# A change to a kernel

A Trainium2 kernel in raw Bass. Each change is traced through the code before it is run; then its result is given, and at the end why.

## The inputs

From the reference program:

~~~python
D_MODEL = 1024
BATCH = 1
SEQ = 1024
DEPTH = 1
DEC_BATCH = 8
DEC_SEQ = 8
PAST_LEN = 256
PAGE_SIZE = 128
POOL_WIDTH = D_MODEL // 4
SGU_WIDTH = D_MODEL // 4
ATT_WIDTH = D_MODEL // 2
MIX_WIDTH = POOL_WIDTH + SGU_WIDTH + ATT_WIDTH
POOL_WINDOWS = (2, 4, 8, 16)
POOL_GROUPS = len(POOL_WINDOWS)
POOL_GROUP_DIM = POOL_WIDTH // POOL_GROUPS
POOL_WMAX = max(POOL_WINDOWS)
POOL_BUF = POOL_WMAX - 1
SGU_GROUPS = 4
SGU_GROUP_DIM = SGU_WIDTH // SGU_GROUPS
SGU_CHUNK = 128
N_HEADS = 8
HEAD_DIM = ATT_WIDTH // N_HEADS
N_KV = 2
REP = N_HEADS // N_KV
N_BRANCH = 3
CMP_BLOCK = 32
CMP_HIDDEN = 2 * HEAD_DIM
SEL_BLOCK = 64
CMP_PER_SEL = SEL_BLOCK // CMP_BLOCK
N_SEL = 16
WINDOW = 512
Q_BLOCK = 128
FORCED_SCORE = 1e4
IN_WIDTH = POOL_WIDTH + 2 * SGU_WIDTH + ATT_WIDTH + N_BRANCH * 2 * N_KV * HEAD_DIM + N_HEADS * N_BRANCH
N_BUCKETS = 32
REL_MAX_DIST = 128
N_EXPERTS = 16
N_GROUPS = 4
EXPERTS_PER_GROUP = N_EXPERTS // N_GROUPS
TOP_K = 2
D_EXPERT = 512
LN_EPS = 1e-5
~~~

The reference program's inputs, by name, type and shape:

~~~text
x_prompt: float32 [1, 1024, 1024]
x_sample: float32 [8, 8, 1024]
cache_cmp_kv: float32 [1, 20, 128, 2, 2, 64]
cache_sel_kv: float32 [1, 20, 128, 2, 2, 64]
state_win_kv: float32 [1, 8, 256, 2, 2, 64]
state_pool: float32 [1, 8, 15, 256]
page_table: int32 [8, 2]
c_prompt: float32 [1, 1024]
c_sample: float32 [8, 1024]
w_in: float32 [1, 1024, 2072]
w_out: float32 [1, 1024, 1024]
pool_w: float32 [1, 4, 64, 64]
pool_scale: float32 [1, 256]
sgu_ln_g: float32 [1, 256]
sgu_ln_b: float32 [1, 256]
sgu_w: float32 [1, 4, 128, 128]
sgu_b: float32 [1, 4, 128]
cmp_pe: float32 [1, 2, 32, 64]
cmp_w1: float32 [1, 2, 2048, 128]
cmp_w2: float32 [1, 2, 128, 64]
rel_bias: float32 [32, 8]
w_mod: float32 [1, 1024, 6144]
b_mod: float32 [1, 6144]
ln_g: float32 [1, 2, 1024]
ln_b: float32 [1, 2, 1024]
router_w: float32 [1024, 16]
router_b: float32 [16]
moe_w_gate: float32 [1, 16, 1024, 512]
moe_w_up: float32 [1, 16, 1024, 512]
moe_w_down: float32 [1, 16, 512, 1024]
~~~

## The kernel

This version passes the check below. Parts that the changes do not touch are left out, as marked.

~~~python
import math
from contextlib import ExitStack
import numpy as np
import concourse.bass as bass
from concourse import mybir
F32, F32R, BF16, I32 = mybir.dt.float32, mybir.dt.float32r, mybir.dt.bfloat16, mybir.dt.int32
ALU, ACT, AX = mybir.AluOpType, mybir.ActivationFunctionType, mybir.AxisListType
P = 128
D = 1024
KT = D // P
SEQ, NB, JS = 1024, 8, 8
NS = NB * JS
NP_TILES = SEQ // P
NT = NP_TILES + 1
TOK = SEQ + NS
PAST, PAGE = 256, 128
NPAGE = PAST // PAGE
# ... lines 18 to 20 left out
HD, NKV, REP, NH = 64, 2, 4, 8
# ... lines 22 to 25 left out
IN_W = G0 + 3 * NH
CB, NC_P, NC_S = 32, SEQ // 32, PAST // 32
WIN_TILES = 4
NBUCK = 32
TABW = 1152
NE, DE, MB = 16, 512, 128
# ... lines 32 to 37 left out
W_, MIX_ = 0, KT * IN_W
# ... lines 39 to 41 left out
VS_ = KT_ + 2 * TOK
KVR_ = VS_ + NT * 256
XH_ = KVR_ + 2 * 3 * KVW
S1_ = XH_ + 3 * D
CPH_ = S1_ + 2816
# ... lines 47 to 49 left out
PART = KT * DE
# ... lines 51 to 62 left out
    ident = np.eye(P)
# ... lines 64 to 125 left out
def allocate(c, drop, *tensors):
# ... lines 127 to 129 left out
    return [c.stacks[-1].enter_context(c.nc.sbuf_tensor(name, [P, n], kind)) for name, n, kind in tensors]
# ... lines 131 to 145 left out
def setup(nc, ctx, t):
# ... lines 147 to 149 left out
    c.psum = ctx.enter_context(nc.psum_tensor("psum", [P, 8 * 512], F32))
    c.sem = lambda name: ctx.enter_context(nc.semaphore(name))
    c.early = []
    def early_sem(name):
        c.early.append(nc.alloc_semaphore(name))
        return c.early[-1]
    c.early_sem = early_sem
    def view(off, *dims):
        n = 1
        for d in dims:
            n *= d
        assert off >= L_ or off + n <= L_
        a = c.low[:, off:off + n] if off < L_ else c.high[:, off - L_:off - L_ + n]
        names = "abcd"[:len(dims)]
        if len(dims) == 1:
            return a
        lhs = " ".join(names)
        return a.rearrange(f"p ({lhs}) -> p {lhs}", **{k: d for k, d in zip(names, dims)})
    c.view = view
    c.bank = lambda b, n=512: c.psum[:, b * 512:b * 512 + n]
    keep = c.keep
    c.ident = keep[:, 0:P]
# ... lines 172 to 174 left out
    c.page = ctx.enter_context(nc.sbuf_tensor("page", [1, NB * NPAGE], I32))
# ... lines 176 to 184 left out
    c.tab_d = nc.dram_tensor("tab_d", (NH, P, TABW), F32).ap()
# ... lines 186 to 189 left out
    c.mix = view(MIX_, KT, TOK)
    c.bias = view(L_, NH, D)
    c.qT = view(QT_, 4, TOK)
    c.kT = view(KT_, 2, TOK)
    c.vs = view(VS_, NT, 2, 2, HD)
# ... lines 195 to 226 left out
    src = c.t["w_mod"][0].rearrange("(k p) n -> p k n", p=P)[:, 4 * hh:4 * hh + 4, v * D:(v + 1) * D]
# ... lines 228 to 250 left out
    src = bass.AP(tensor=c.t["b_mod"].tensor, offset=v * D, ap=[[0, 9], [1, D]])
# ... lines 252 to 257 left out
    nc, t, sem = c.nc, c.t, c.early_sem
# ... lines 259 to 374 left out
def block_projection(c):
    nc, t, sem = c.nc, c.t, c.early_sem
# ... lines 377 to 388 left out
     link) = (sem(n) for n in (
         "xT_ready", "h_act", "h_dve", "z_ready", "z_act", "z_dve", "q_done", "q_evac", "kT_ready", "kT_evac",
         "pd_ready", "pd_evac", "po_ready", "po_evac", "sg_ready", "sgo_ready", "so_ready", "so_evac", "vn_ready",
         "st_ready", "sqrt_done", "v_copied", "sg_tmp", "vn_link"))
# ... lines 393 to 397 left out
    with nc.Block() as block:
# ... lines 399 to 616 left out
        def _(dve):
            links = [0]
            def linked(ins):
                links[0] += 1
                ins.then_inc(link, 1)
                dve.wait_ge(link, links[0])
            def h_part(i):
# ... lines 624 to 632 left out
                for k in range(KT):
                    src = c.bank(k // 4)[:, (k % 4) * P:(k % 4) * P + NS].rearrange("p (b j) -> p b j", b=NB)
                    dst = hT[i % 2][:, k, 0:NS].rearrange("p (b j) -> p b j", b=NB)
                    scale = c.modT[:, KT + k, 1:9].unsqueeze(2).to_broadcast([P, NB, JS])
# ... lines 637 to 641 left out
            for i in range(NT + 1):
                last = i - 1
# ... lines 644 to 654 left out
                if i >= 1:
# ... lines 656 to 667 left out
                    bias = c.sgu_b if last < smp else c.sgu_bS
# ... lines 669 to 693 left out
C2_ = KVR_ + 5120
NATW_ = W_ + 12480
def block_compression(c):
    nc, t, sem = c.nc, c.t, c.early_sem
    NPAIR = (SEQ + NB * PAST) // 2
    xcT = c.view(W_, 4, NPAIR)
    w1 = c.view(W_ + 4 * NPAIR, 2, CB // 2, P)
    o = W_ + 4 * NPAIR + 2 * (CB // 2) * P
# ... lines 702 to 704 left out
    pe_n = c.view(o + P, P)
    peT = c.view(o + 2 * P, 2, CB // 2)
    hid = c.view(o + 2 * P + 32, 2, 2, NC_P + NC_S * NB)
    assert o + 2 * P + 32 + 384 <= NATW_
# ... lines 709 to 715 stand in the diff
    nat_in = [sem(f"nat_in{s}") for s in range(3)]
    nt_ps, nt_ev, pe_ps, pe_ev, hid_ps, hid_ev, kc_ps, kc_ev, zeroed = (sem(n) for n in (
        "nt_ps", "nt_ev", "pe_ps", "pe_ev", "hid_ps", "hid_ev", "kc_ps", "kc_ev", "zeroed"))
    c.natw_in, c.gate_done = c.sem("natw_in"), c.sem("gate_done")
    tiles = NPAIR // P
    n_dma = [0, 0, 0]
    need = []
    for n in range(tiles):
        n_dma[n % 3] += 2 if n < 4 else 4
        need.append(16 * n_dma[n % 3])
    with nc.Block() as block:
        @block.sync
        def _(sp):
            sp.dma_start(pe_n[0:32, :], t["cmp_pe"][0].rearrange("s (c q) d -> (s c) (q d)", q=2)).then_inc(pe_in, 16)
            for n in range(tiles):
                if n >= 3:
                    sp.wait_ge(nt_ps, n - 2)
                dst = nat[n % 3]
                if n < 4:
                    src = t["o_cmp_p"][0, 0, n * 256:(n + 1) * 256].rearrange("(p q) s g d -> p q (s g) d", q=2)
                    for q in range(2):
                        sp.dma_start(dst[:, :, q, :], src[:, q]).then_inc(nat_in[n % 3], 16)
                else:
                    b = n - 4
                    for pg in range(NPAGE):
                        at = b * NPAGE + pg
                        page = sp.value_load(c.page[0:1, at:at + 1], min_val=0, max_val=t["cache_cmp_kv"].shape[1] - 1)
                        src = t["cache_cmp_kv"][0, bass.ds(page, 1)].rearrange("n (p q) s g d -> p q (n s g) d", q=2)
                        for q in range(2):
                            sp.dma_start(dst[64 * pg:64 * pg + 64, :, q, :], src[:, q]).then_inc(nat_in[n % 3], 16)
# ... lines 746 to 752 left out
        def _(pe):
# ... lines 754 to 775 left out
            for x in range(4):
                pe.matmul(c.bank(4)[32 * x:32 * x + 32, 0:HD], hid[:, 1, x % 2, 0:NC_P], w2[:, 1, :], start=True, stop=True)
            for g in range(2):
                mm = pe.matmul(c.bank(5)[0:NB * NC_S, HD * g:HD * g + HD], hid[:, 1, g, NC_P:], w2[:, 1, :],
# ... lines 780 to 782 left out
        def _(act):
# ... lines 784 to 786 left out
                               ACT.Gelu_apprx_tanh).then_inc(hid_ev, 1)
            act.activation(c.gates[:, 0:NP_TILES, :].rearrange("p a b -> p (a b)"),
                           c.gates[:, 0:NP_TILES, :].rearrange("p a b -> p (a b)"), ACT.Sigmoid).then_inc(c.gate_done, 1)
            act.activation(c.gates[0:NS, NP_TILES, :], c.gates[0:NS, NP_TILES, :], ACT.Sigmoid).then_inc(c.gate_done, 1)
# ... lines 791 to 797 stand in the diff
            for n in range(tiles):
                dve.wait_ge(nt_ps, n + 1)
                for s in range(2):
                    a = None
                    for g in range(2):
                        a = dve.tensor_tensor(
                            xcT[:, 2 * s + g, n * P:(n + 1) * P].rearrange("p (n c) -> p n c", c=CB // 2),
                            c.bank(n % 2)[:, (2 * s + g) * P:(2 * s + g + 1) * P].rearrange("p (n c) -> p n c", c=CB // 2),
                            peT[:, s, :].unsqueeze(1).to_broadcast([P, 8, CB // 2]), ALU.add)
                a.then_inc(nt_ev, 1)
            dve.wait_ge(kc_ps, 1)
            dve.wait_ge(zeroed, 1)
            dve.tensor_copy(c.kcS, c.bank(6)[:, 0:nblk])
# ... lines 811 to 817 stand in the diff
def block_decode_attention(c):
    nc, t, sem = c.nc, c.t, c.early_sem
    nat_sel = c.view(W_, NB * NPAGE, 256)
    nats = [nat_sel, c.nat_win]
    kTs = [c.view(W_ + 4096 + 2048 * s, NB, PAST) for s in range(2)]
    o = W_ + 8192
# ... lines 824 to 831 left out
    mx = c.view(o, 12); sm = c.view(o + 12, 12); cf = c.view(o + 24, 12); o += 36
    pbuf = [c.view(o + WK * s, WK) for s in range(2)]; o += 2 * WK
    pT = [c.view(o + 3 * P * s, 3, P) for s in range(2)]; o += 6 * P
# ... lines 835 to 843 left out
    with nc.Block() as block:
# ... lines 845 to 851 left out
        def _(pe):
# ... lines 853 to 869 left out
            def keys(br):
# ... lines 871 to 878 left out
            def scores(u):
                br, g, half = units[u]
                if u >= 2:
                    pe.wait_ge(s_ev, u - 1)
                if br == 1:
                    pe.wait_ge(kt_ev, 4)
                if br == 2:
                    pe.wait_ge(kt_ev, 8)
                lo = HD * g
                q = qs[lo:lo + HD, half, :]
                if br == 0:
                    pe.matmul(c.bank(u % 2)[:, 0:NS], q, c.kcS[lo:lo + HD, NC_P:], start=True, stop=True).then_inc(s_ps, 1)
                    return
                for b4 in range(4):
                    pe.matmul(c.bank(u % 2)[32 * b4:32 * b4 + 32, 0:PAST], q[:, 32 * b4:32 * b4 + 32],
                              kTs[br - 1][lo:lo + HD, 4 * half + b4, :], start=True, stop=True)
                pe.matmul(c.bank(u % 2)[:, PAST:WK], q, c.kT[lo:lo + HD, br - 1, SEQ:], start=True, stop=True).then_inc(s_ps, 1)
# ... lines 896 to 905 left out
            def values(u):
                br, g, half = units[u]
                pe.wait_ge(t_ev, u + 1)
                if u >= 2:
                    pe.wait_ge(o_ev, u - 1)
                elif u == 0:
                    pe.wait_ge(g_ev, 1)
                out = c.bank(4 + u % 2)[:, 0:HD]
                if br == 0:
                    pe.matmul(out, pT[u % 2][0:NS, 0, :], c.vcS[0:NS, g, :], start=True, stop=True).then_inc(o_ps, 1)
                    return
                pe.matmul(out, pT[u % 2][0:NS, 2, :], c.vs[0:NS, NP_TILES, br - 1, g, :], start=True, stop=False,
                          skip_group_check=True)
                for b4 in range(4):
                    for pg in range(NPAGE):
                        mm = pe.matmul(out[32 * b4:32 * b4 + 32, :], pT[u % 2][:, pg, 32 * b4:32 * b4 + 32],
                                       nats[br - 1][:, (4 * half + b4) * NPAGE + pg, P + HD * g:P + HD * g + HD],
                                       start=False, stop=(pg == NPAGE - 1), skip_group_check=True)
                mm.then_inc(o_ps, 1)
# ... lines 925 to 940 left out
        def _(act):
            for u, (br, g, half) in enumerate(units):
                w = NS if br == 0 else WK
                act.wait_ge(s_ev, u + 1)
                act.activation(pbuf[u % 2][:, 0:w], pbuf[u % 2][:, 0:w], ACT.Exp, bias=mx[:, u:u + 1], scale=-1.0,
                               accum_out=sm[:, u:u + 1]).then_inc(e_ev, 1)
        @block.vector
        def _(dve):
            links = [0]
            def linked(ins):
                links[0] += 1
                ins.then_inc(link, 1)
                dve.wait_ge(link, links[0])
# ... lines 954 to 959 left out
            for g in range(2):
                dve.wait_ge(bs_ps, g + 1)
                for half in range(2):
                    dve.tensor_copy(bS[:, g, half, 0:PAST], c.bank(6 + g)[:, 0:PAST])
                    for dst, at in ((bS[:, g, half, PAST:], PAST), (bC[:, g, half, :], 272)):
                        dst = dst.rearrange("p (b j) -> p b j", b=NB)
                        src = c.bank(6 + g)[:, at:at + JS].unsqueeze(1).to_broadcast([P, NB, JS])
# ... lines 967 to 974 left out
            for n in range(8):
                dve.wait_ge(kt_ps, n + 1)
                dst = kTs[1 - n // 4][:, :, :].rearrange("p b s -> p (b s)")[:, (n % 4) * 512:(n % 4) * 512 + 512]
                dve.tensor_copy(dst, c.bank(2 + n % 2)).then_inc(kt_ev, 1)
            def soft(u):
                br, g, half = units[u]
                w = NS if br == 0 else WK
                dve.wait_ge(s_ps, u + 1)
                if u >= 2:
                    dve.wait_ge(t_ps, u - 1)
                bias = bC if br == 0 else bS
                dve.tensor_tensor_reduce(pbuf[u % 2][:, 0:w], c.bank(u % 2)[:, 0:w], bias[:, g, half, :], -1.0, 3e38,
                                         ALU.add, ALU.min, mx[:, u:u + 1]).then_inc(s_ev, 1)
            def turned(u):
                dve.wait_ge(t_ps, u + 1)
                if u >= 2:
                    dve.wait_ge(o_ps, u - 1)
                if units[u][0] == 0:
                    dve.tensor_copy(pT[u % 2][0:NS, 0, :], c.bank(2 + u % 2)[0:NS, 0:P]).then_inc(t_ev, 1)
                else:
                    dve.tensor_copy(pT[u % 2][:, 0:2, :], c.bank(2 + u % 2)[:, 0:256].rearrange("p (a b) -> p a b", a=2))
                    dve.tensor_copy(pT[u % 2][0:NS, 2, :], c.bank(2 + u % 2)[0:NS, 256:384]).then_inc(t_ev, 1)
            def gather(u):
# ... lines 998 to 1008 left out
                a.then_inc(o_ev, 1)
                dve.wait_ge(o_ev, u + 1)
            n = len(units)
            for s in range(n + 2):
                if s < n:
                    soft(s)
                if 1 <= s <= n:
                    turned(s - 1)
# ... lines 1017 to 1019 left out
                a = dve.tensor_copy(acc2[:, :, :, d, :].rearrange("p g h d -> p (g h) d"),
                                    acc.rearrange("p g h d -> p (g h) d"))
            a.then_inc(a2_ev, 1)
            for g in range(2):
# ... lines 1024 to 1199 stand in the diff
            links = [0]
            def linked(ins):
# ... lines 1202 to 1280 stand in the diff
    return bass.AP(tensor=c.mod_d.tensor, offset=6 * D + v * D, ap=[[6 * D, NB], [0, JS], [1, D]])
def block_output(c):
    nc, t, sem = c.nc, c.t, c.sem
    o = W_ + KT * D
# ... lines 1285 to 1287 left out
    assert o + 8 * D + 24 <= MIX_
# ... lines 1289 to 1299 left out
    (o_ps, o_ev, st_ready, sq, nrm, x1_a, x1_ready, h2_ready, t_ps, t_act, t_dve, r_ps, r_ev, link, rs_done) = (
        sem(n) for n in ("oo_ps", "oo_ev", "o_st", "o_sq", "o_nrm", "x1_a", "x1_ready", "h2_ready", "ot_ps", "ot_act",
                         "ot_dve", "r_ps", "r_ev", "o_link", "rs_done"))
    wo_hi, wo_lo, mix_hi, mix_lo = (sem(n) for n in ("wo_hi", "wo_lo", "mix_hi", "mix_lo"))
    smp = NP_TILES
    with nc.Block() as block:
        @block.sync
        def _(sp):
            sp.dma_start(rw, t["router_w"].rearrange("(k p) e -> p k e", p=P)).then_inc(r_in, 16)
            sp.dma_start(c.rb, row_broadcast(t["router_b"], 0, NE)).then_inc(r_in, 16)
            for v, dst in ((2, g1), (4, sc2), (3, sh2)):
                sp.dma_start(dst, row_broadcast(c.mod_d, v * D, D)).then_inc(vec_in, 16)
            def load_x(i):
                T = tile_rows(i)
                src = t["x_prompt"][0, i * P:(i + 1) * P, :] if i < smp else t["x_sample"].rearrange("b j d -> (b j) d")
# ... lines 1315 to 1333 left out
        def _(pe):
# ... lines 1335 to 1348 left out
            def route(i):
# ... lines 1350 to 1359 left out
                pe.wait_ge(t_act, i + 1)
                pe.wait_ge(t_dve, i + 1)
# ... lines 1362 to 1372 left out
        def _(act):
            def part(i):
# ... lines 1375 to 1378 left out
                act.activation(x1[i % 2][0:T, :], t0[0:T, :], ACT.Identity, bias=nmr[0:T, :], scale=rstd[0:T, :]).then_inc(nrm, 1)
            def turned(i):
                T = tile_rows(i)
                act.wait_ge(t_ps, i + 1)
                if i >= 1:
                    act.wait_ge(r_ps, i)
                act.copy(h2T[:, 0:4, 0:T], c.bank(4).rearrange("p (k q) -> p k q", k=4)[:, :, 0:T]).then_inc(t_act, 1)
            def high_parts(i):
                T = tile_rows(i)
                if i >= 2:
# ... lines 1389 to 1395 stand in the diff
            for i in range(NT + 2):
                if i >= 2:
                    turned(i - 2)
                if i < NT:
# ... lines 1400 to 1403 left out
        def _(pool):
            pool.wait_ge(ln_in, 32)
            for i in range(NT):
                T = tile_rows(i)
                pool.wait_ge(nrm, i + 1)
                pool.tensor_tensor(x1[i % 2][0:T, :], x1[i % 2][0:T, :], lng[0:T, :], ALU.mult).then_inc(x1_a, 1)
# ... lines 1410 to 1413 left out
        def _(dve):
            links = [0]
            def linked(ins):
                links[0] += 1
                ins.then_inc(link, 1)
                dve.wait_ge(link, links[0])
# ... lines 1420 to 1450 left out
            def turned(i):
                T = tile_rows(i)
                dve.wait_ge(t_ps, i + 1)
                if i >= 1:
                    dve.wait_ge(r_ps, i)
                dve.tensor_copy(h2T[:, 4:8, 0:T], c.bank(5).rearrange("p (k q) -> p k q", k=4)[:, :, 0:T]).then_inc(t_dve, 1)
# ... lines 1457 to 1484 left out
    nc, t, sem = c.nc, c.t, c.sem
# ... lines 1486 to 1493 left out
    strict, key16, key4, limits, before, slot_n, tok_id, place_n = (
        new(*d) for d in ((P,), (NE,), (4,), (8,), (NE, NE), (MAX_SLOTS + 1,), (NT,), (P,)))
    consts = c.scratch[:, 0:off[0]]
    s, grp, y, y2, tmp, oh1, oh2, m, dest = (new(NT, NE) for _ in range(9))
# ... lines 1498 to 1505 left out
    sg, cnt_ready, cnt_ps, dest_ready, ids_ps, tab_ready, link = (
        sem(n) for n in ("sig_ready", "cnt_ready", "cnt_ps", "dest_ready", "ids_ps", "tab_ready", "r_link"))
# ... lines 1508 to 1518 left out
            def linked(ins):
                links[0] += 1
                ins.then_inc(link, 1)
                dve.wait_ge(link, links[0])
# ... lines 1523 to 1615 left out
    for (p, nk, n), name in zip(PARTS, ("moe_w_gate", "moe_w_up", "moe_w_down")):
# ... lines 1617 to 1619 left out
        src = c.t[name][0, e].rearrange("(k p) f -> p k f", p=P) if isinstance(e, int) else \
            c.t[name][0, bass.ds(e, 1)].rearrange("a (k p) f -> p (a k) f", p=P)
        dst = c.raw[:, PART * p:PART * (p + 1)].rearrange("p (k f) -> p k f", k=nk)
        sp.dma_start(dst, src).then_inc(c.raw_in[p], 16)
def block_experts(c):
    nc, t, sem = c.nc, c.t, c.sem
# ... lines 1626 to 1631 left out
        sem(n) for n in ("xb_in", "x8_ps", "x8_hi", "x8_lo", "gate8_done", "up8_done", "down8_done", "silu8", "a_ready",
                         "a_ps", "a_hi", "a_lo", "y_act", "y_dve", "y_out", "id_set", "fetches", "fill_out", "filled"))
# ... lines 1634 to 1833 left out
    nc, t, sem = c.nc, c.t, c.sem
# ... lines 1835 to 1848 left out
    b_done, d_done, y_sum, g2_done, a_done, st_ready, sq, rs_done, n_done, g_done, link = (
        sem(n) for n in ("b9_done", "d9_done", "y9_sum", "g29_done", "a9_done", "s9_ready", "s9_sq", "s9_rs", "n9_done", "g9_done", "l9"))
# ... lines 1851 to 1905 left out
            def linked(ins):
                links[0] += 1
                ins.then_inc(link, 1)
                dve.wait_ge(link, links[0])
# ... lines 1910 to 2003 left out
~~~

## The check

Each version is built for the chip and then run in the instruction-level simulator with its race detector on. The run must end, and the outputs must be finite and agree with the reference within bounds. A version can fail by a data race, a semaphore race, a deadlock, NaN or inf, wrong values, a read of memory that it has not written, or a refusal by the build. The simulator fills memory that was never written with NaN and refuses most reads of bytes that still belong to an earlier tile. The race detector takes semaphore waits and drains, with what follows from them, as order. Queue order serves between TensorE's matmuls and transposes, except in the row-tile case below; on another engine it does not order a compute instruction's write after an earlier compute instruction's read, whatever the distance. It also counts as data races, when nothing orders them, two engines on one PSUM bank and 32-partition quadrant, reads included; two matmuls from different row tiles of one tiling mode into one bank and quadrant; and two Pool instructions in which different Q7 cores both read or both write the same 16 partitions, the cores being counted from each operand's start partition. A wait on an engine's compute instruction covers its earlier compute instructions. Most reads of SBUF or PSUM bytes last written under another tensor's name are refused, padding included.

## Change 1, to the kernel above

~~~diff
--- before.py
+++ after.py
@@ -709,7 +709,7 @@
     nblk = NC_P + NC_S * NB
     c.kcS = c.view(C2_, nblk)
     c.kc_bd = c.view(C2_ + 96, 2, NC_P)
-    c.vc_bd = c.view(C2_ + 160, 4, HD)
+    c.vc2 = c.view(C2_ + 160, 2, P)
     c.vcS = c.view(C2_ + 416, 2, HD)
     c.nat_win = c.view(NATW_, NB * NPAGE, 256)
     cw_in, pe_in = sem("cw_in"), sem("pe_in")
@@ -791,7 +791,7 @@
         @block.vector
         def _(dve):
             dve.memset(c.kc_bd, 0.0)
-            dve.memset(c.vc_bd, 0.0).then_inc(zeroed, 1)
+            dve.memset(c.vc2, 0.0).then_inc(zeroed, 1)
             dve.wait_ge(pe_ps, 1)
             dve.tensor_copy(peT, c.bank(7)[:, 0:32].rearrange("p (s c) -> p s c", s=2)).then_inc(pe_ev, 1)
             dve.wait_ge(pe_ev, 1)
@@ -811,7 +811,8 @@
             for g in range(2):
                 dve.tensor_copy(c.kc_bd[HD * g:HD * g + HD, g, :], c.bank(6)[HD * g:HD * g + HD, 0:NC_P])
             for x in range(4):
-                dve.tensor_copy(c.vc_bd[32 * x:32 * x + 32, x, :], c.bank(4)[32 * x:32 * x + 32, 0:HD])
+                at = HD * (x % 2)
+                dve.tensor_copy(c.vc2[32 * x:32 * x + 32, x // 2, at:at + HD], c.bank(4)[32 * x:32 * x + 32, 0:HD])
             dve.tensor_copy(c.vcS[0:NB * NC_S, :, :], c.bank(5)[0:NB * NC_S, 0:P].rearrange("p (g d) -> p g d", g=2))\
                 .then_inc(kc_ev, 1)
             dve.wait_ge(kc_ev, 1)
@@ -1024,176 +1025,219 @@
                 for half in range(2):
                     dve.wait_ge(f_ps, 2 * g + half + 1)
                 for r in range(REP):
-                    h = REP * g + r
-                    lo = HD * (h % 2)
+                    lo = HD * g
                     src = c.bank(6 + g)[lo:lo + HD, 0:256].rearrange("p (b r j) -> p b r j", b=NB, r=REP)[:, :, r, :]
-                    dve.tensor_copy(c.mix[lo:lo + HD, 4 + h // 2, SEQ:].rearrange("p (b j) -> p b j", b=NB), src).then_inc(f_ev, 1)
+                    dve.tensor_copy(c.mix[lo:lo + HD, 4 + r, SEQ:].rearrange("p (b j) -> p b j", b=NB), src).then_inc(f_ev, 1)
             dve.wait_ge(f_ev, 8)
 def retire_early_semaphores(c):
     c.nc.clear_and_free_semaphores(c.early)
     c.nc.all_engine_barrier()
 def block_prompt_attention(c):
     nc, t, sem = c.nc, c.t, c.sem
-    NU = 16 * NP_TILES
+    NPAIR = 8 * NP_TILES
     c.w_out = c.view(W_, KT, D)
-    kz = c.view(W_ + KT * D, 2, NKV, SEQ)
-    pb = [c.view(KVR_ + D * s, D) for s in range(3)]
-    pT = [c.view(KVR_ + D * (3 + s), KT, P) for s in range(2)]
+    o = W_ + KT * D
+    pb = [c.view(o + 2 * D * s, 2, D) for s in range(3)]
+    o += 6 * D
+    bias_w = c.view(o, NH, P)
+    cf_wide = [c.view(o + D + 512 * s, NH, HD) for s in range(2)]
+    assert o + 2 * D <= W_ + KT * IN_W
+    pT = [c.view(KVR_ + 2 * D * s, 2, KT, P) for s in range(2)]
     o = C2_ + 544
-    oa = c.view(o, NH, HD)
-    pc, pcT, tmp = c.view(o + 512, NH, NC_P), c.view(o + 768, 2, P), c.view(o + 1024, NH, HD)
+    cfT = [c.view(o + 512 * s, 512) for s in range(2)]
+    pc, pcT = c.view(o + 1024, NH, NC_P), c.view(o + 1280, 2, P)
     o += 1536
-    mx, sm, cf = c.view(o, 3), c.view(o + 4, 16), c.view(o + 20, NH)
-    cm, cs = c.view(o + 28, NH), c.view(o + 36, NH)
-    assert o + 44 <= C2_ + 2304
+    mx, sm, cf = c.view(o, 6), c.view(o + 6, 16), [c.view(o + 22 + NH * s, NH) for s in range(2)]
+    cm, cs = c.view(o + 38, NH), c.view(o + 46, NH)
+    assert o + 54 <= C2_ + 2304
     edge_f = c.view(CPH_ + 1072, P)
-    edge = c.view(CPH_ + 1200, HD).bitcast(BF16)
-    ident_b = c.view(CPH_ + 1264, HD).bitcast(BF16)
-    (s_ps, s_ev, e_ev, t_ps, t_dve, t_act, v_ps, o_ev, cs_ps, cs_ev, ce_ev, cn_ev, co_ps, co_ev, edge_set,
-     link, zero_set) = (sem(n) for n in ("ps_ps", "ps_ev", "pexp_ev", "pt_ps", "pt_dve", "pt_act", "pv_ps", "po_ev", "cs_ps", "cs_ev",
-                               "ce_ev", "cn_ev", "co_ps", "co_ev", "edge_set", "p_link", "pc_zero"))
-    c.w_out_in, kz_done = sem("w_out_in"), sem("kz_done")
-    def unit(s):
-        i, br, slot = s // 16, s % 16 // 8, s % 8
+    (s_ps, s_ev, e_ev, t_ps, r_dve, r_act, v_ps, o_ev, cs_ev, ce_ev, cn_ev, cf_ev, wide, window_set, link, zero_set) = (
+        sem(n) for n in ("ps_ps", "ps_ev", "pexp_ev", "pt_ps", "pr_dve", "pr_act", "pv_ps", "po_ev", "cs_ev", "ce_ev",
+                         "cn_ev", "cf_ev", "cf_wide", "window_set", "p_link", "pc_zero"))
+    c.w_out_in = c.sem("w_out_in")
+    def pair(p):
+        i, br, j = p // 8, p % 8 // 4, p % 4
         k0 = max(0, i - WIN_TILES) if br else 0
-        return i, br, slot // 2, slot % 2, k0, i + 1 - k0
-    turns, number = [], {}
-    for s in range(NU + 2):
-        if 0 <= s - 2 < NU:
-            turns.append(("unit", s - 2))
-        if s < NU and s % 16 == 6 and s >= 16:
-            turns.append(("result", s // 16 - 1))
-        if s < NU and s % 16 == 8:
-            turns.append(("compressed", s // 16))
-    turns.append(("result", NP_TILES - 1))
-    for n, what in enumerate(turns):
-        number[what] = n
-    def by_act(what):
-        return what[0] == "unit" and unit(what[1])[5] > 4
-    act_before = [sum(by_act(w) for w in turns[:n]) for n in range(len(turns) + 1)]
+        return i, br, j, k0, i + 1 - k0
+    def pieces(p):
+        i, br, j, k0, nk = pair(p)
+        if nk <= 4:
+            return ((0, nk),)
+        return ((0, nk - 4), (nk - 4, 4))
+    first_piece = [sum(len(pieces(n)) for n in range(p)) for p in range(NPAIR + 1)]
+    number, by_act = {}, []
+    def turn_number(what, on_act):
+        number[what] = len(by_act)
+        by_act.append(on_act)
+    for p in range(NPAIR + 4):
+        if 0 <= p - 2 < NPAIR:
+            for g in range(2):
+                for n in range((pair(p - 2)[4] + 3) // 4):
+                    turn_number(("pair", p - 2, g, n), n == 0)
+        if p < NPAIR and p % 8 == 1:
+            turn_number(("c_scores", p // 8), False)
+        if p < NPAIR and p % 8 == 3:
+            turn_number(("c_turn", p // 8), False)
+        if p < NPAIR and p % 8 == 4:
+            turn_number(("c_values", p // 8), True)
+        if 0 <= p - 3 < NPAIR and (p - 3) % 4 == 3:
+            turn_number(("scale", (p - 3) // 4), True)
+    act_upto = [sum(by_act[:n]) for n in range(len(by_act) + 1)]
+    dve_upto = [n - act_upto[n] for n in range(len(by_act) + 1)]
+    def turn_bank(what):
+        return c.bank(4 + number[what] % 2)
+    def last_turn(p):
+        return number["pair", p, 1, (pair(p)[4] + 3) // 4 - 1]
     with nc.Block() as block:
         @block.sync
         def _(sp):
-            sp.dma_start(c.w_out, t["w_out"][0].rearrange("(k p) n -> p k n", p=P)).then_inc(c.w_out_in, 16)
+            rows = t["w_out"][0]
+            sp.dma_start(c.w_out[:, 0:4, :], rows[0:512].rearrange("(k p) n -> p k n", p=P)).then_inc(c.w_out_in, 16)
+            for g in range(NKV):
+                src = rows[512 + 256 * g:768 + 256 * g].rearrange("(j d) n -> d j n", d=HD)
+                sp.dma_start(c.w_out[HD * g:HD * g + HD, 4:8, :], src).then_inc(c.w_out_in, 16)
         @block.tensor
         def _(pe):
             def bank_free(what):
-                n = number[what]
-                if n:
-                    pe.wait_ge(t_dve, n)
-                    if act_before[n]:
-                        pe.wait_ge(t_act, act_before[n])
-            def scores(s):
-                i, br, j, g, k0, nk = unit(s)
-                if s >= 2:
-                    pe.wait_ge(s_ev, s - 1)
-                if s % 16 == 0:
-                    pe.wait_ge(kz_done, 4 * (i + 1))
-                base = (s % 2) * 1024
-                edge_here = br == 1 and i >= WIN_TILES
-                for c0 in range(0, nk * P, 512):
-                    w = min(512, nk * P - c0)
-                    masked = edge_here and c0 == 0
-                    mm = pe.matmul(c.psum[:, base + c0:base + c0 + w], c.qT[:, j, i * P:(i + 1) * P],
-                                   kz[:, br, g, k0 * P + c0:k0 * P + c0 + w], start=True, stop=not masked)
-                    if masked:
-                        if s == 16 * WIN_TILES + 8:
-                            pe.wait_ge(edge_set, 2)
-                        mm = pe.matmul(c.psum[:, base:base + P], ident_b, edge, start=False, stop=True)
+                n = number[what] - 2
+                if n < 0:
+                    return
+                if by_act[n]:
+                    pe.wait_ge(r_act, act_upto[n + 1])
+                else:
+                    pe.wait_ge(r_dve, dve_upto[n + 1])
+            def scores(p, m):
+                i, br, j, k0, nk = pair(p)
+                at, n = pieces(p)[m]
+                q = first_piece[p] + m
+                if q >= 2:
+                    pe.wait_ge(s_ev, 2 * (q - 1))
+                for g in range(2):
+                    rows = slice(HD * g, HD * g + HD)
+                    keys = slice((k0 + at) * P, (k0 + at + n) * P)
+                    mm = pe.matmul(c.bank(2 * g + q % 2)[:, 0:n * P], c.qT[rows, j, i * P:(i + 1) * P], c.kT[rows, br, keys],
+                                   start=True, stop=True)
                 mm.then_inc(s_ps, 1)
-            def turn(s):
-                nk = unit(s)[5]
-                pe.wait_ge(e_ev, s + 1)
-                bank_free(("unit", s))
+            def turn(p, g, n):
+                what = ("pair", p, g, n)
+                if n == 0:
+                    pe.wait_ge(e_ev, 2 * p + g + 1)
+                bank_free(what)
+                for k in range(4 * n, min(4 * n + 4, pair(p)[4])):
+                    mm = pe.transpose(turn_bank(what)[:, (k - 4 * n) * P:(k - 4 * n + 1) * P], pb[p % 3][:, g, k * P:(k + 1) * P], c.ident)
+                mm.then_inc(t_ps, 1)
+            def values(p):
+                i, br, j, k0, nk = pair(p)
+                last = last_turn(p) + 1
+                pe.wait_ge(r_act, act_upto[last])
+                if nk > 4:
+                    pe.wait_ge(r_dve, dve_upto[last])
+                if j == 0 and i >= 1:
+                    pe.wait_ge(o_ev, 2 * (i - 1) + br + 1)
                 for k in range(nk):
-                    mm = pe.transpose(c.psum[:, 2048 + k * P:2048 + (k + 1) * P], pb[s % 3][:, k * P:(k + 1) * P], c.ident)
-                mm.then_inc(t_ps, 1)
-            def values(s):
-                i, br, j, g, k0, nk = unit(s)
-                pe.wait_ge(t_dve, number["unit", s] + 1)
-                if nk > 4:
-                    pe.wait_ge(t_act, act_before[number["unit", s] + 1])
-                if s % 8 == 0:
-                    if br == 0 and i >= 1:
-                        pe.wait_ge(o_ev, 2 * i - 1)
-                    if br == 1:
-                        pe.wait_ge(co_ev, i + 1)
-                slot = s % 8
-                for k in range(nk):
-                    mm = pe.matmul(c.bank(6 + br)[:, slot * HD:(slot + 1) * HD], pT[s % 2][:, k, :], c.vs[:, k0 + k, br, g, :],
-                                   start=(k == 0), stop=(k == nk - 1))
+                    for g in range(2):
+                        mm = pe.matmul(c.bank(6 + br)[HD * g:HD * g + HD, j * P:(j + 1) * P], c.vs[:, k0 + k, br, g, :],
+                                       pT[p % 2][:, g, k, :], start=(k == 0), stop=(k == nk - 1))
                 mm.then_inc(v_ps, 1)
             def compressed_scores(i):
-                if i >= 1:
-                    pe.wait_ge(o_ev, 2 * i)
+                what = ("c_scores", i)
+                bank_free(what)
                 for j in range(REP):
-                    mm = pe.matmul(c.bank(7)[:, 64 * j:64 * j + 64], c.qT[:, j, i * P:(i + 1) * P],
+                    mm = pe.matmul(turn_bank(what)[:, 64 * j:64 * j + 64], c.qT[:, j, i * P:(i + 1) * P],
                                    c.kc_bd.rearrange("p g n -> p (g n)"), start=True, stop=True)
-                mm.then_inc(cs_ps, 1)
+                mm.then_inc(t_ps, 1)
             def compressed_turn(i):
+                what = ("c_turn", i)
                 pe.wait_ge(cn_ev, i + 1)
-                bank_free(("compressed", i))
+                bank_free(what)
                 flat = pc.rearrange("p h n -> p (h n)")
                 for m in range(2):
-                    mm = pe.transpose(c.bank(4)[:, m * P:(m + 1) * P], flat[:, m * P:(m + 1) * P], c.ident)
+                    mm = pe.transpose(turn_bank(what)[:, m * P:(m + 1) * P], flat[:, m * P:(m + 1) * P], c.ident)
                 mm.then_inc(t_ps, 1)
             def compressed_values(i):
-                pe.wait_ge(t_dve, number["compressed", i] + 1)
-                for m in range(2):
-                    mm = pe.matmul(c.bank(7)[:, 256 * m:256 * m + 256], pcT[:, m, :], c.vc_bd.rearrange("p x d -> p (x d)"),
-                                   start=True, stop=True)
-                mm.then_inc(co_ps, 1)
-            def result_turn(i):
-                pe.wait_ge(o_ev, 2 * i + 2)
-                bank_free(("result", i))
-                flat = oa.rearrange("p h d -> p (h d)")
+                what = ("c_values", i)
+                pe.wait_ge(r_dve, dve_upto[number["c_turn", i] + 1])
+                bank_free(what)
+                for j in range(REP):
+                    mm = pe.matmul(turn_bank(what)[:, j * P:(j + 1) * P], c.vc2[:, j % 2, :], pcT[:, j // 2, :], start=True, stop=True)
+                mm.then_inc(t_ps, 1)
+            def scale_turn(b):
+                what = ("scale", b)
+                pe.wait_ge(wide, b + 1)
+                bank_free(what)
+                flat = cf_wide[b % 2].rearrange("p h d -> p (h d)")
                 for m in range(4):
-                    mm = pe.transpose(c.bank(4)[:, m * P:(m + 1) * P], flat[:, m * P:(m + 1) * P], c.ident)
+                    mm = pe.transpose(turn_bank(what)[:, m * P:(m + 1) * P], flat[:, m * P:(m + 1) * P], c.ident)
                 mm.then_inc(t_ps, 1)
-            for s in range(NU + 3):
-                i, r = s // 16, s % 16
-                if 0 <= s - 2 < NU:
-                    turn(s - 2)
-                if s < NU:
-                    scores(s)
-                    if r == 5:
-                        compressed_scores(i)
-                    if r == 6 and i >= 1:
-                        result_turn(i - 1)
-                    if r == 8:
-                        compressed_turn(i)
-                    if r == 9:
-                        compressed_values(i)
-                if s >= 3:
-                    values(s - 3)
-            result_turn(NP_TILES - 1)
+            for p in range(NPAIR + 4):
+                n_turn = (pair(p - 2)[4] + 3) // 4 if 0 <= p - 2 < NPAIR else 0
+                n_piece = len(pieces(p)) if p < NPAIR else 0
+                if n_turn:
+                    turn(p - 2, 0, 0)
+                if n_piece:
+                    scores(p, 0)
+                if n_turn == 2:
+                    turn(p - 2, 0, 1)
+                if n_turn:
+                    turn(p - 2, 1, 0)
+                if n_piece == 2:
+                    scores(p, 1)
+                if n_turn == 2:
+                    turn(p - 2, 1, 1)
+                if p < NPAIR and p % 8 == 1:
+                    compressed_scores(p // 8)
+                if p < NPAIR and p % 8 == 3:
+                    compressed_turn(p // 8)
+                if p < NPAIR and p % 8 == 4:
+                    compressed_values(p // 8)
+                if 0 <= p - 3 < NPAIR:
+                    values(p - 3)
+                    if (p - 3) % 4 == 3:
+                        scale_turn((p - 3) // 4)
         @block.gpsimd
         def _(pool):
-            for i in range(NP_TILES):
-                tile = slice(i * P, (i + 1) * P)
-                for g in range(NKV):
-                    own, other = slice(HD * g, HD * g + HD), slice(HD - HD * g, 2 * HD - HD * g)
-                    pool.memset(kz[other, :, g, tile], 0.0).then_inc(kz_done, 1)
-                    pool.tensor_copy(kz[own, :, g, tile], c.kT[own, :, tile]).then_inc(kz_done, 1)
+            pool.tensor_tensor(bias_w, c.bias[:, :, 384:512], edge_f.unsqueeze(1).to_broadcast([P, NH, P]), ALU.add).then_inc(window_set, 1)
+            for b in range(2 * NP_TILES):
+                pool.wait_ge(cf_ev, b + 1)
+                if b >= 2:
+                    pool.wait_ge(t_ps, number["scale", b - 2] + 1)
+                pool.tensor_copy(cf_wide[b % 2], cf[b % 2].unsqueeze(2).to_broadcast([P, NH, HD])).then_inc(wide, 1)
         @block.scalar
         def _(act):
-            for s in range(NU + 2):
-                if s >= 2 and by_act(("unit", s - 2)):
-                    u = s - 2
-                    nk = unit(u)[5]
-                    act.wait_ge(t_ps, number["unit", u] + 1)
-                    act.wait_ge(v_ps, u - 1)
-                    act.copy(pT[u % 2][:, 4:nk, :].rearrange("p k q -> p (k q)"), c.bank(5)[:, 0:(nk - 4) * P]).then_inc(t_act, 1)
-                if s < NU:
-                    i, br, j, g, k0, nk = unit(s)
-                    act.wait_ge(s_ev, s + 1)
-                    if i >= 1:
-                        act.wait_ge(o_ev, 2 * (i - 1) + br + 1)
-                    act.activation(pb[s % 3][:, 0:nk * P], pb[s % 3][:, 0:nk * P], ACT.Exp, bias=mx[:, s % 3:s % 3 + 1],
-                                   scale=-1.0, accum_out=sm[:, s % 16:s % 16 + 1]).then_inc(e_ev, 1)
-                if s < NU and s % 16 == 5:
-                    n = 4 * (s // 16 + 1)
-                    act.wait_ge(cs_ev, s // 16 + 1)
+            for p in range(NPAIR + 4):
+                if p >= 7 and p % 4 == 3:
+                    b = (p - 7) // 4
+                    what = ("scale", b)
+                    act.wait_ge(t_ps, number[what] + 1)
+                    if b >= 2:
+                        act.wait_ge(o_ev, b - 1)
+                    act.copy(cfT[b % 2], turn_bank(what)).then_inc(r_act, 1)
+                if 0 <= p - 2 < NPAIR:
+                    nk = pair(p - 2)[4]
+                    n = min(4, nk)
+                    if p >= 4:
+                        act.wait_ge(v_ps, p - 3)
+                    for g in range(2):
+                        what = ("pair", p - 2, g, 0)
+                        act.wait_ge(t_ps, number[what] + 1)
+                        act.copy(pT[p % 2][:, g, 0:n, :].rearrange("p k q -> p (k q)"), turn_bank(what)[:, 0:n * P]).then_inc(r_act, 1)
+                if p < NPAIR and p % 8 == 5:
+                    what = ("c_values", p // 8)
+                    act.wait_ge(t_ps, number[what] + 1)
+                    act.copy(c.mix[:, 4:8, p // 8 * P:(p // 8 + 1) * P], turn_bank(what).rearrange("p (j q) -> p j q", j=REP)).then_inc(r_act, 1)
+                if p < NPAIR:
+                    i, br, j, k0, nk = pair(p)
+                    if j == 0 and i >= 1:
+                        act.wait_ge(cf_ev, 2 * (i - 1) + br + 1)
+                    for g in range(2):
+                        act.wait_ge(s_ev, 2 * (first_piece[p + 1] - 1) + g + 1)
+                        x = pb[p % 3][:, g, 0:nk * P]
+                        slot = 8 * br + 2 * j + g
+                        at = 2 * (p % 3) + g
+                        act.activation(x, x, ACT.Exp, bias=mx[:, at:at + 1], scale=-1.0, accum_out=sm[:, slot:slot + 1]).then_inc(e_ev, 1)
+                if p < NPAIR and p % 8 == 1:
+                    n = 4 * (p // 8 + 1)
+                    act.wait_ge(cs_ev, p // 8 + 1)
                     act.activation(pc[:, :, 0:n], pc[:, :, 0:n], ACT.Exp).then_inc(ce_ev, 1)
         @block.vector
         def _(dve):
@@ -1202,79 +1246,95 @@
                 links[0] += 1
                 ins.then_inc(link, 1)
                 dve.wait_ge(link, links[0])
-            def soft(s):
-                i, br, j, g, k0, nk = unit(s)
-                w = nk * P
-                dve.wait_ge(s_ps, s + 1)
-                if s >= 3:
-                    dve.wait_ge(t_ps, number["unit", s - 3] + 1)
-                dve.tensor_tensor_reduce(pb[s % 3][:, 0:w], c.psum[:, (s % 2) * 1024:(s % 2) * 1024 + w],
-                                         c.bias[:, 4 * g + j, D - w:D], -1.0, 3e38, ALU.add, ALU.min,
-                                         mx[:, s % 3:s % 3 + 1]).then_inc(s_ev, 1)
-            def turned(what, dst, src):
+            def soft(p, m):
+                i, br, j, k0, nk = pair(p)
+                at, n = pieces(p)[m]
+                q = first_piece[p] + m
+                dve.wait_ge(s_ps, q + 1)
+                if p >= 3 and m == 0:
+                    dve.wait_ge(t_ps, last_turn(p - 3) + 1)
+                masked = br == 1 and i >= WIN_TILES and at == 0
+                if masked and p == 8 * WIN_TILES + 4:
+                    dve.wait_ge(window_set, 1)
+                for g in range(2):
+                    h = 4 * g + j
+                    k = D - (nk - at) * P
+                    bias = bias_w[:, h, :] if masked else c.bias[:, h, k:k + n * P]
+                    least = mx[:, 2 * (p % 3) + g:2 * (p % 3) + g + 1]
+                    if m:
+                        dve.wait_ge(s_ev, 2 * q + g - 1)
+                    dve.tensor_tensor_reduce(pb[p % 3][:, g, at * P:(at + n) * P], c.bank(2 * g + q % 2)[:, 0:n * P], bias, -1.0,
+                                             least if m else 3e38, ALU.add, ALU.min, least).then_inc(s_ev, 1)
+            def turned(p, g):
+                what = ("pair", p, g, 1)
+                n = pair(p)[4] - 4
                 dve.wait_ge(t_ps, number[what] + 1)
-                dve.tensor_copy(dst, src).then_inc(t_dve, 1)
+                if p >= 2 and g == 0:
+                    dve.wait_ge(v_ps, p - 1)
+                dve.tensor_copy(pT[p % 2][:, g, 4:4 + n, :], turn_bank(what)[:, 0:n * P].rearrange("p (k q) -> p k q", k=n)).then_inc(r_dve, 1)
             def weighted(out, sums, i, br):
                 linked(dve.tensor_scalar(out, sums, 1e-30, None, ALU.max))
                 linked(dve.reciprocal(out, out))
                 gate = c.gates[:, i, :].rearrange("p (g j r) -> p j g r", g=2, j=4)[:, :, :, br]
-                linked(dve.tensor_tensor(out.rearrange("p (j g) -> p j g", g=2), out.rearrange("p (j g) -> p j g", g=2), gate, ALU.mult))
-            def branch_result(i, br):
-                weighted(cf, sm[:, 8 * br:8 * br + 8], i, 1 + br)
-                dve.wait_ge(v_ps, 16 * i + 8 * br + 8)
-                linked(dve.tensor_tensor(tmp, c.bank(6 + br).rearrange("p (h d) -> p h d", d=HD),
-                                         cf.unsqueeze(2).to_broadcast([P, NH, HD]), ALU.mult))
-                if br == 0:
-                    dve.wait_ge(co_ev, i + 1)
-                o = oa.rearrange("p (g j) d -> p j g d", g=2)
-                dve.tensor_tensor(o, o, tmp.rearrange("p (j g) d -> p j g d", g=2), ALU.add).then_inc(o_ev, 1)
-                dve.wait_ge(o_ev, 2 * i + br + 1)
+                return dve.tensor_tensor(out.rearrange("p (j g) -> p j g", g=2), out.rearrange("p (j g) -> p j g", g=2), gate, ALU.mult)
+            def branch_scale(b):
+                i, br = b // 2, b % 2
+                dve.wait_ge(e_ev, 8 * (b + 1))
+                weighted(cf[br], sm[:, 8 * br:8 * br + 8], i, 1 + br).then_inc(cf_ev, 1)
+            def branch_result(b):
+                i, br = b // 2, b % 2
+                dve.wait_ge(r_act, act_upto[number["scale", b] + 1])
+                dve.wait_ge(v_ps, 4 * b + 4)
+                linked(dve.tensor_tensor(cfT[br], c.bank(6 + br), cfT[br], ALU.mult))
+                if br == 1:
+                    dve.wait_ge(o_ev, b)
+                out = c.mix[:, 4:8, i * P:(i + 1) * P]
+                dve.tensor_tensor(out, out, cfT[br].rearrange("p (j q) -> p j q", j=REP), ALU.add).then_inc(o_ev, 1)
             def compressed_soft(i):
                 n = 4 * (i + 1)
                 x0 = 927 - P * i
-                dve.wait_ge(cs_ps, i + 1)
-                if i >= 1:
-                    dve.wait_ge(t_ps, number["compressed", i - 1] + 1)
+                what = ("c_scores", i)
+                dve.wait_ge(t_ps, number[what] + 1)
                 view = pc[:, :, 0:n].rearrange("p (j g) n -> p j g n", g=2)
-                linked(dve.tensor_tensor(view, c.bank(7)[:, 0:256].rearrange("p (j g n) -> p j g n", j=4, g=2)[:, :, :, 0:n],
-                                         c.bias[:, :, x0:x0 + 32 * (n - 1) + 1:32].rearrange("p (g j) n -> p j g n", g=2), ALU.add))
+                dve.tensor_tensor(view, turn_bank(what)[:, 0:256].rearrange("p (j g n) -> p j g n", j=4, g=2)[:, :, :, 0:n],
+                                  c.bias[:, :, x0:x0 + 32 * (n - 1) + 1:32].rearrange("p (g j) n -> p j g n", g=2), ALU.add).then_inc(r_dve, 1)
+                dve.wait_ge(r_dve, dve_upto[number[what] + 1])
                 linked(dve.tensor_reduce(cm, pc[:, :, 0:n], AX.X, ALU.max))
                 linked(dve.tensor_scalar(cm, cm, -1e29, None, ALU.max))
                 dve.tensor_tensor(pc[:, :, 0:n], pc[:, :, 0:n], cm.unsqueeze(2).to_broadcast([P, NH, n]), ALU.subtract).then_inc(cs_ev, 1)
+            def compressed_weights(i):
+                n = 4 * (i + 1)
                 dve.wait_ge(ce_ev, i + 1)
                 linked(dve.tensor_reduce(cs, pc[:, :, 0:n], AX.X, ALU.add))
-                weighted(cs, cs, i, 0)
+                linked(weighted(cs, cs, i, 0))
                 dve.tensor_tensor(pc[:, :, 0:n], pc[:, :, 0:n], cs.unsqueeze(2).to_broadcast([P, NH, n]), ALU.mult).then_inc(cn_ev, 1)
             dve.memset(pc, 0.0).then_inc(zero_set, 1)
-            dve.tensor_copy(edge, edge_f).then_inc(edge_set, 1)
-            dve.tensor_copy(ident_b, c.ident).then_inc(edge_set, 1)
             dve.wait_ge(zero_set, 1)
-            for s in range(NU + 3):
-                i, r = s // 16, s % 16
-                if 0 <= s - 2 < NU:
-                    u = s - 2
-                    n = min(4, unit(u)[5])
-                    if u >= 2:
-                        dve.wait_ge(v_ps, u - 1)
-                    turned(("unit", u), pT[u % 2][:, 0:n, :], c.bank(4)[:, 0:n * P].rearrange("p (k q) -> p k q", k=n))
-                if s < NU:
-                    soft(s)
-                    if r == 5:
-                        compressed_soft(i)
-                    if r == 6 and i >= 1:
-                        turned(("result", i - 1), c.mix[:, 4:8, (i - 1) * P:i * P], c.bank(4).rearrange("p (m q) -> p m q", m=4))
-                    if r == 8:
-                        turned(("compressed", i), pcT, c.bank(4)[:, 0:256].rearrange("p (m q) -> p m q", m=2))
-                    if r == 9:
-                        dve.wait_ge(co_ps, i + 1)
-                        if i >= 1:
-                            dve.wait_ge(t_ps, number["result", i - 1] + 1)
-                        dve.tensor_copy(oa.rearrange("p (g j) d -> p j g d", g=2),
-                                        c.bank(7).rearrange("p (j g d) -> p j g d", j=4, g=2)).then_inc(co_ev, 1)
-                if s >= 3 and (s - 3) % 8 == 7:
-                    branch_result((s - 3) // 16, (s - 3) % 16 // 8)
-            turned(("result", NP_TILES - 1), c.mix[:, 4:8, SEQ - P:SEQ], c.bank(4).rearrange("p (m q) -> p m q", m=4))
-            dve.wait_ge(t_dve, len(turns))
+            for p in range(NPAIR + 4):
+                i, r = p // 8, p % 8
+                n_piece = len(pieces(p)) if p < NPAIR else 0
+                two = 0 <= p - 2 < NPAIR and pair(p - 2)[4] > 4
+                if n_piece:
+                    soft(p, 0)
+                if two:
+                    turned(p - 2, 0)
+                if n_piece == 2:
+                    soft(p, 1)
+                if two:
+                    turned(p - 2, 1)
+                if p < NPAIR and r == 1:
+                    compressed_soft(i)
+                if p < NPAIR and r == 2:
+                    compressed_weights(i)
+                if p < NPAIR and r == 3:
+                    what = ("c_turn", i)
+                    dve.wait_ge(t_ps, number[what] + 1)
+                    dve.tensor_copy(pcT, turn_bank(what)[:, 0:256].rearrange("p (m q) -> p m q", m=2)).then_inc(r_dve, 1)
+                if p >= 4 and p % 4 == 0 and p <= NPAIR:
+                    branch_scale(p // 4 - 1)
+                if p >= 7 and p % 4 == 3:
+                    branch_result((p - 7) // 4)
+            dve.wait_ge(o_ev, 2 * NP_TILES)
 def row_broadcast(ap, offset, n, rows=P):
     return bass.AP(tensor=ap.tensor, offset=offset, ap=[[0, rows], [1, n]])
 def sample_rows(c, v):
@@ -1389,7 +1449,7 @@
                     act.wait_ge(o_ps, i - 1)
                 act.copy(mixed[i % 2][0][:, :, 0:T], c.mix[:, :, i * P:i * P + T]).then_inc(mix_hi, 1)
             high_parts(0)
-            act.wait_ge(c.w_out_in, 16)
+            act.wait_ge(c.w_out_in, 48)
             for k in range(KT):
                 act.copy(wo[0][:, k, :], c.w_out[:, k, :]).then_inc(wo_hi, 1)
             high_parts(1)
~~~

### Trace

1. The diff, hunk by hunk.
- Compression views: `vc_bd` (4×64) becomes `vc2` (2×128), the same 256 columns at C2_+160; the memset and four copies follow.
- Decode: the final copies go to partitions `HD*g`, mix column `4 + r`.
- Prompt attention: works on pairs, with new `pb`, `bias_w`, `cf_wide`, `pT`, `cfT`, `mx`, `cf`. Score banks are 0-3, turn banks 4/5 by `number % 2`, value banks 6/7. Drain semaphores are `r_act` and `r_dve`, and turn completion is `t_ps`.
- `w_out` is loaded by three DMAs, rows permuted; the output block now waits for 48.
- Pool builds `bias_w` and `cf_wide`; ACT drains first turns, c_values and scale; DVE drains second turns, c_scores and c_turn.

2. `vc2`. Copy x writes rows 32x, slot x//2, columns 64*(x%2). In `pcT`, head pair j, group g sits in half j//2, row 32*(2*(j%2)+g). So x = 2*(j%2)+g, slot j%2, columns 64g. The matmul `c.vc2[:, j % 2, :]` by `pcT[:, j // 2, :]` yields partition 64g+d, and zeros elsewhere mask the other heads. This agrees.

3. `w_out`. Rows 512+256g+64j+d go to partition 64g+d, k=4+j. Mix has the same layout in the prompt part and, with r for j, in the decode part. Three increments of 16 give 48. The old source rows covered both partition halves of banks 6+g, by h%2; the lines producing both are largely left out, and nothing printed contradicts the read.

4. Space. `pT` takes 4096 of the 5120 columns between KVR_ and C2_. `cfT` takes 1024, `pc` 256 and `pcT` 256, which makes 1536. This fits, and the asserts cover the rest.

5. Score banks. Group g uses bank 2g+q%2, with row tile 0 for g=0 and row tile 64 for g=1, so different row tiles never share a bank. `s_ev >= 2*(q-1)` covers both reads of piece q-2. Pieces for nk=5 are (0,1),(1,4). The running minimum for m=1 waits for 2q+g-1, exactly piece q-1's increment for that g. The masked piece uses bias columns 384:512, which equals D-5*128.

6. Value banks. g=0 and g=1 write partitions 0-63 and 64-127, so their interleaved groups lie in different quadrants. The Trainium skill's PSUM page makes the cleared zero region bank by quadrant, so the two starts do not clear each other. Each j finishes before the next begins, and data of earlier j stay.

7. Turn numbering at the start, by the numbering loop:
- p=1: c_scores 0 (DVE).
- p=2: pair 0 → 1, 2.
- p=3: pair 1 → 3, 4; c_turn 5 (DVE).
- p=4: pair 2 → 6, 7; c_values 8 (ACT).
- p=5: pair 3 → 9, 10.
- p=6: pair 4 → 11, 12; scale 13.

The PE loop issues in this order, so `t_ps` counts are right. The question is whether ACT drains in this order too, since `act_upto` assumes it.

8. ACT order. Scale b is turned at p=4b+6 and drained first at p=4b+7, in order. c_values i is numbered in trip 8i+4. ACT drains it under `p % 8 == 5`, after the pair copies of that trip. In trip 5 ACT therefore drains 9, 10, 8, whereas the count assumes 8, 9, 10.

9. Effect at i=0. Turn 10 calls `bank_free`: n=8, by_act true, `r_act >= act_upto[9]` = 7 (turns 1,2,3,4,6,7,8). Real increments before trip 5 are six, and the copy of turn 9 makes the seventh. PE thus transposes turn 10 into bank 4 while c_values 8 is undrained. Is that a race? ACT's copy of turn 10 waits for `t_ps >= 11` and comes before its c_values read, so the read is ordered after the overwrite. Turn 12 waits for `act_upto[11]` = 9, reached only after the c_values copy. All is ordered, but columns 0:128 of the compressed result are replaced by pair 3's transposed probabilities: finite wrong numbers. i=1 to 3 run likewise, with one turn per group.

10. i=4, trip p=37. `turn(35, ...)` has i=4, br=0, nk=5, so two turns per group. Let c_values 4 be N, with A ACT turns before it. The numbers are g0n0=N+1 (ACT), g0n1=N+2 (DVE), g1n0=N+3 (ACT), g1n1=N+4 (DVE).
- PE issues N+1, since n=N-1 (pair 34's DVE turn) is drained by DVE.
- ACT copies N+1: `r_act` = A+1.
- PE at N+2: n=N, needs `act_upto[N+1]` = A+1, passes and overwrites c_values.
- PE at N+3: n=N+1, needs `act_upto[N+2]` = A+2, and blocks at A+1.
- ACT's next instruction is the g=1 copy of pair 35, waiting for `t_ps >= N+4`, the completion of N+3.

The g=1 copy, whose increment would raise `r_act` to A+2, is held by that wait, and the c_values copy, which the count A+2 includes, stands behind it. DVE never increments `r_act`. PE waits for ACT and ACT waits for PE: a closed cycle on any schedule.

11. Could something stop earlier, in trips 0 to 36?
- `pT`: ACT waits `v_ps >= p-3`, the end of pair p-4, and buffer parity matches.
- `pb` and `mx`: DVE waits for the last turn of p-3, which follows both Exps.
- `sm`: ACT waits for `cf_ev` before reusing slots. `branch_scale(b)` waits `e_ev` 8(b+1), all eight Exps of the branch.
- `cf`: `branch_scale(b+2)` follows `branch_result(b)`, which waits for scale b and, through it, Pool's read.
- `cfT`: ACT waits `o_ev >= b-1`, so result b-2 is done.
- mix: `branch_result(0)` waits `r_act >= act_upto[14]`, reached only by scale 0's copy, after the c_values copy.
- `pcT`: its rewrite waits for the next c_turn, after c_values on PE.

Each of these closes. Every drain semaphore has a single incrementing engine, so no semaphore race shows.

12. Weighing. The wrong compressed values of step 9 would only be seen in outputs. The cycle at p=37 is certain and prevents the run from ending, so the forecast is a hang. The main uncertainty is the unseen builder handling of a pointer initial value in `tensor_tensor_reduce`.

Verdict before the run: it deadlocks (chance of passing: 2 in 100).

### Result

The version deadlocked.

~~~text
DeadlockException: Deadlock detected!
simulate(): machine quiescent with 29 timeline(s) still parked — deadlock:
  core 0 I-4207: parked on SemWait { wait: SyncWait { sync_type: semaphore, id: 127, ant_name: Some("pr_act"), wait_mode: sem_ge_imm, wait_value: Some(84), wait_reg: None }, receive_overhead_ns: 29 }
  core 0 I-5405: parked on SemWait { wait: SyncWait { sync_type: semaphore, id: 133, ant_name: Some("cf_ev"), wait_mode: sem_ge_imm, wait_value: Some(10), wait_reg: None }, receive_overhead_ns: 8 }
  core 0 I-5800: parked on SemWait { wait: SyncWait { sync_type: semaphore, id: 125, ant_name: Some("pt_ps"), wait_mode: sem_ge_imm, wait_value: Some(102), wait_reg: None }, receive_overhead_ns: 8 }
[cut]
~~~

## Trying a fix

Step 10 found it. With A = 82 and N = 98, `pr_act` 84 is PE's wait for A+2 before turn N+3, and `pt_ps` 102 is ACT's wait for N+4. `cf_ev` 10 is Pool waiting behind them. ACT must drain `c_values` in trip `p % 8 == 4`, where it is numbered.

~~~diff
--- before.py
+++ after.py
@@ -1222,5 +1222,5 @@
                         act.wait_ge(t_ps, number[what] + 1)
                         act.copy(pT[p % 2][:, g, 0:n, :].rearrange("p k q -> p (k q)"), turn_bank(what)[:, 0:n * P]).then_inc(r_act, 1)
-                if p < NPAIR and p % 8 == 5:
+                if p < NPAIR and p % 8 == 4:
                     what = ("c_values", p // 8)
                     act.wait_ge(t_ps, number[what] + 1)
~~~

ACT now drains 6, 7, 8 and then 9, 10, which is the numbered order, so `act_upto` is right for `c_values` and its bank is not reused early. The new wait stands before Exp of pair 8i+4, while PE reaches `compressed_values` needing only Exps of earlier pairs, so no new cycle appears. The mix columns are still written before `branch_result` adds. What remains is a hidden fault after trip 37 or in the decode rows fed by left-out lines. Chance of passing: 88 in 100.

The patched version passed the check.

The pass confirms that the deadlock is gone and that the outputs agree with the reference; the patched version was not run on a chip. The patch cures the fault, and adds no wait. ACT's Exps of pair 8i+4 now stand behind the compressed values copy. The head of trip 8i+5, before the pair copies, would keep the counted order too.

## Why change 1 failed

The deciding rule comes from the code: a wait for a cumulative count covers a drain only if that drain is among, or ordered before one of, the increments that bring the semaphore to the count, and it can be met only if none of those increments stands behind something that waits for the waiter. Before the change the compressed values stood in bank 7 outside the shared numbering, with `co_ps` and `co_ev` of their own, and ACT drained only long unit turns, in order. A chip would hang too, since the Trainium skill's PSUM page makes ScalarE's queue strict FIFO and nothing else increments `r_act`.

The trace in hindsight. Step 10 decided it, resting on step 8's order mismatch. The second fault, step 9's overwrite of c_values 0 by turn 10, rests on the same misplaced copy, and the patched version does not have it; its wrong values were not seen, because the run stopped first. Step 3 rested on left-out lines for the decode sources, and step 12 left open the pointer initial value in `tensor_tensor_reduce`; the pass of the patched version settles both for the checker.

To carry over. When waits on a cumulative semaphore are computed from a numbering shared by several engines, list each engine's increments in its own program order and compare them with the numbering. Do so in the trip where a one-off drain falls, and again in the first trip where the number of turns per item changes.
